# Double-width SBUF tiles for the split activations, one 512-column matmul stream in the up blocks, and a re-divided block pool

A Trainium2 kernel in Tile, reviewed for correctness before it was run.

## The reference

~~~python
import jax, jax.numpy as jnp
from jax import lax
import numpy as np
D_MODEL = 1024
BATCH = 1
SEQ = 512
DEPTH = 1
CHUNK = 128
RET_HEADS = 4
RET_DK = 128
RET_DV = 256
RET_QK_W = RET_HEADS * RET_DK
RET_V_W = RET_HEADS * RET_DV
SGU_GROUPS = 4
SGU_W = 1024
SGU_GW = SGU_W // SGU_GROUPS
D_FF = 2816
CONV_W = 3
ROPE_BASE = 10000.0
EPS = 1e-6
IN_SPLITS = (RET_QK_W, RET_QK_W, RET_V_W, RET_V_W, SGU_W, SGU_W, D_MODEL, D_MODEL)
IN_W = sum(IN_SPLITS)
kernel_name = "hybrid_retention_sgu_convffn_block"
def _rmsnorm(x, g):
    xf = x.astype(jnp.float32)
    y = xf * lax.rsqrt(jnp.mean(xf * xf, axis=-1, keepdims=True) + EPS)
    return (y * g.astype(jnp.float32)).astype(x.dtype)
def _layernorm(x, g=None, b=None):
    xf = x.astype(jnp.float32)
    mu = jnp.mean(xf, axis=-1, keepdims=True)
    var = jnp.mean(jnp.square(xf - mu), axis=-1, keepdims=True)
    y = (xf - mu) * lax.rsqrt(var + EPS)
    if g is not None:
        y = y * g.astype(jnp.float32) + b.astype(jnp.float32)
    return y.astype(x.dtype)
def _rotary(t):
    S, d = t.shape[1], t.shape[-1]
    half = d // 2
    inv_freq = 1.0 / (ROPE_BASE ** (jnp.arange(half, dtype=jnp.float32) / half))
    ang = jnp.arange(S, dtype=jnp.float32)[:, None] * inv_freq[None, :]
    cos = jnp.cos(ang)[None, :, None, :].astype(t.dtype)
    sin = jnp.sin(ang)[None, :, None, :].astype(t.dtype)
    t1, t2 = t[..., :half], t[..., half:]
    return jnp.concatenate([t1 * cos - t2 * sin, t1 * sin + t2 * cos], axis=-1)
def _to_chunks(t):
    B, S, H, d = t.shape
    return t.reshape(B, S // CHUNK, CHUNK, H, d).transpose(0, 3, 1, 2, 4)
def _from_chunks(t):
    B, H, N, C, d = t.shape
    return t.transpose(0, 2, 3, 1, 4).reshape(B, N * C, H, d)
def _retention_one_direction(q, k, v, log_gamma, strict):
    dt = q.dtype
    idx = jnp.arange(CHUNK, dtype=jnp.float32)
    diff = idx[:, None] - idx[None, :]
    mask = (diff > 0) if strict else (diff >= 0)
    lg = log_gamma[:, None, None]
    dmat = jnp.where(mask[None], jnp.exp(jnp.where(mask, diff, 0.0)[None] * lg), 0.0)
    s = jnp.einsum('bhncd,bhnmd->bhncm', q, k) * dmat[None, :, None].astype(dt)
    intra = jnp.einsum('bhncm,bhnme->bhnce', s, v)
    zeta = jnp.exp((CHUNK - 1.0 - idx)[None, :] * log_gamma[:, None]).astype(dt)
    xi = jnp.exp((idx + 1.0)[None, :] * log_gamma[:, None]).astype(dt)
    decay_c = jnp.exp(CHUNK * log_gamma).astype(dt)[None, :, None, None]
    kv = jnp.einsum('bhnmd,bhnme->nbhde', k, v * zeta[None, :, None, :, None])
    def step(state, kv_n):
        return decay_c * state + kv_n, state
    _, r_prev = lax.scan(step, jnp.zeros_like(kv[0]), kv)
    cross = jnp.einsum('bhncd,nbhde->bhnce', q * xi[None, :, None, :, None], r_prev)
    return intra + cross
def _retention_branch(q, k, v, g, ret_decay_logit, w_ret_o):
    B, S, _ = q.shape
    q = _rotary(q.reshape(B, S, RET_HEADS, RET_DK))
    k = _rotary(k.reshape(B, S, RET_HEADS, RET_DK)) * (RET_DK ** -0.5)
    v = v.reshape(B, S, RET_HEADS, RET_DV)
    log_gamma = jax.nn.log_sigmoid(ret_decay_logit.astype(jnp.float32))
    fwd = _retention_one_direction(_to_chunks(q), _to_chunks(k), _to_chunks(v), log_gamma[0], False)
    qb, kb, vb = (jnp.flip(t, axis=1) for t in (q, k, v))
    bwd = _retention_one_direction(_to_chunks(qb), _to_chunks(kb), _to_chunks(vb), log_gamma[1], True)
    o = _from_chunks(fwd) + jnp.flip(_from_chunks(bwd), axis=1)
    o = _layernorm(o).reshape(B, S, RET_V_W)
    return (o * jax.nn.silu(g)) @ w_ret_o
def _sgu_branch(u, sv, sgu_ln_g, sgu_ln_b, w_spatial, b_spatial, w_sgu_o):
    B, S, _ = u.shape
    u = jax.nn.gelu(u)
    sv = _layernorm(jax.nn.gelu(sv), sgu_ln_g, sgu_ln_b)
    svc = sv.reshape(B, S // CHUNK, CHUNK, SGU_GROUPS, SGU_GW)
    mixed = jnp.einsum('gpq,bnqgc->bnpgc', w_spatial, svc) + b_spatial.T[None, None, :, :, None]
    y = u * mixed.reshape(B, S, SGU_W)
    return y @ w_sgu_o
def _conv_gated_mlp(h, w_up, conv_w, conv_b, w_down):
    hid = h @ w_up
    c = hid.shape[-1]
    hid = lax.conv_general_dilated(
        hid, conv_w.reshape(CONV_W, 1, c), window_strides=(1,),
        padding=((CONV_W // 2, CONV_W // 2),),
        dimension_numbers=('NWC', 'WIO', 'NWC'), feature_group_count=c) + conv_b
    a, b = jnp.split(hid, 2, axis=-1)
    return (jax.nn.gelu(a) * b) @ w_down
def setup_inputs(seed: int = 0) -> dict:
    key = jax.random.key(seed)
    ks = jax.random.split(key, 20)
    f32 = jnp.float32
    nrm = lambda k, shape, s: jax.random.normal(k, shape, f32) * s
    gamma0 = 1.0 - 2.0 ** (-5.0 - np.arange(RET_HEADS, dtype=np.float32))
    logit0 = jnp.asarray(np.log(gamma0) - np.log1p(-gamma0), f32)
    return {
        "x": nrm(ks[0], (BATCH, SEQ, D_MODEL), 1.0),
        "g_pre_mix": 1.0 + nrm(ks[1], (D_MODEL,), 0.05),
        "w_in": nrm(ks[2], (D_MODEL, IN_W), D_MODEL ** -0.5),
        "ret_decay_logit": logit0[None, :] + nrm(ks[3], (2, RET_HEADS), 0.1),
        "sgu_ln_g": 1.0 + nrm(ks[4], (SGU_W,), 0.05),
        "sgu_ln_b": nrm(ks[5], (SGU_W,), 0.02),
        "w_spatial": nrm(ks[6], (SGU_GROUPS, CHUNK, CHUNK), CHUNK ** -0.5),
        "b_spatial": nrm(ks[7], (SGU_GROUPS, CHUNK), 0.02),
        "w_ret_o": nrm(ks[8], (RET_V_W, D_MODEL), RET_V_W ** -0.5),
        "w_sgu_o": nrm(ks[9], (SGU_W, D_MODEL), SGU_W ** -0.5),
        "w_out": nrm(ks[10], (D_MODEL, D_MODEL), D_MODEL ** -0.5),
        "g_post_mix": 1.0 + nrm(ks[11], (D_MODEL,), 0.05),
        "g_pre_ffn": 1.0 + nrm(ks[12], (D_MODEL,), 0.05),
        "w_up": nrm(ks[13], (D_MODEL, 2 * D_FF), D_MODEL ** -0.5),
        "conv_w": nrm(ks[14], (CONV_W, 2 * D_FF), CONV_W ** -0.5),
        "conv_b": nrm(ks[15], (2 * D_FF,), 0.02),
        "w_down": nrm(ks[16], (D_FF, D_MODEL), D_FF ** -0.5),
        "g_post_ffn": 1.0 + nrm(ks[17], (D_MODEL,), 0.05),
    }
def reference(x, g_pre_mix, w_in, ret_decay_logit, sgu_ln_g, sgu_ln_b, w_spatial, b_spatial,
              w_ret_o, w_sgu_o, w_out, g_post_mix, g_pre_ffn, w_up, conv_w, conv_b, w_down,
              g_post_ffn):
    for _ in range(DEPTH):
        h = _rmsnorm(x, g_pre_mix)
        proj = h @ w_in
        q, k, v, g, u, sv, a_ret, a_sgu = jnp.split(proj, list(np.cumsum(IN_SPLITS)[:-1]), axis=-1)
        y_ret = _retention_branch(q, k, v, g, ret_decay_logit, w_ret_o)
        y_sgu = _sgu_branch(u, sv, sgu_ln_g, sgu_ln_b, w_spatial, b_spatial, w_sgu_o)
        merged = jax.nn.sigmoid(a_ret) * y_ret + jax.nn.sigmoid(a_sgu) * y_sgu
        x = x + _rmsnorm(merged @ w_out, g_post_mix)
        h2 = _rmsnorm(x, g_pre_ffn)
        x = x + _rmsnorm(_conv_gated_mlp(h2, w_up, conv_w, conv_b, w_down), g_post_ffn)
    return x
_drawn_inputs = setup_inputs
def setup_inputs(seed=0):
    import zlib
    import numpy as np
    out = dict(_drawn_inputs(seed))
    spreads = {}
    factors = {'sgu_ln_b': 4.193, 'b_spatial': 4.633, 'conv_b': 3.396}
    for name, (base, spread) in spreads.items():
        noise = np.random.default_rng([zlib.crc32(name.encode()), seed]).standard_normal(out[name].shape)
        drawn = base * np.exp(spread * noise) if base else spread * noise
        out[name] = __import__('jax').numpy.asarray(drawn.astype(out[name].dtype))
    for name, factor in factors.items():
        out[name] = (out[name] * factor).astype(out[name].dtype)
    return out
~~~

## The kernel before

This version passed the check below.

Parts that the change does not touch are left out, as marked.

~~~python
from contextlib import ExitStack
import numpy as np
import concourse.bass as bass
import concourse.tile as tile
from concourse import mybir
from concourse.masks import make_identity
from concourse._compat import with_exitstack
F32 = mybir.dt.float32
F32R = mybir.dt.float32r
AF = mybir.ActivationFunctionType
ALU = mybir.AluOpType
P = 128
D = 1024
S = 512
NT = S // P
KD = D // P
DFF = 2816
NF = DFF // P
H = 4
DK = 128
DV = 256
EPS = 1e-6
NW = 146
U0, GATE0, GATE1 = 32, 40, 72
LOOK = 4
NBLK = 76
WARM = 18
RES_OUT = 6
DOWN0 = NW - NF
DP = 9
WHOLE = NF - 2 * DP
EAGER = 7
UP0 = DOWN0 - 2 * NF
EARLY = 4
COUPLES = [(i, i + 1) for i in range(4, 20, 2)]
PRE, LNG, LNB = 0, 8, 16
CW, CB = 24, 24 + 3 * 2 * NF
DEC = CB + 2 * NF
NPAR = DEC + 8
@with_exitstack
def tile_block(ctx: ExitStack, tc, xT, x, wall, par, cs, wsp, bsp, gpost, gpre, gffn, out):
    nc = tc.nc
    sb = ctx.enter_context(tc.tile_pool(name="sb", bufs=1))
    pp = ctx.enter_context(tc.tile_pool(name="pp", bufs=8, space=bass.MemoryType.PSUM))
    dp_ = ctx.enter_context(tc.tile_pool(name="dp", bufs=1, space=bass.MemoryType.DRAM))
    uid = [0]
    def nm(s):
        uid[0] += 1
        return f"{s}_{uid[0]}"
    def blk(dt=F32, n="blk", shape=(P, S)):
        return sb.tile(list(shape), dt, tag="blk", bufs=NBLK, name=nm(n))
    def tmp(n="tmp", shape=(P, S)):
        return sb.tile(list(shape), F32, tag="tmp", bufs=6, name=nm(n))
    def halves(n):
        return [blk(n=n), blk(n=n)]
    def small(n, w, bufs=2):
        return sb.tile([P, w], F32, tag=n, bufs=bufs, name=nm(n))
    def ps(shape=(P, S)):
        return pp.tile(list(shape), F32, tag="ps", name=nm("ps"))
    def const(n, shape):
        return sb.tile(list(shape), F32, tag=n, bufs=1, name=n)
    def copy(o, i):
        nc.scalar.activation(out=o, in_=i, func=AF.Copy)
    def as32(t):
        return t.bitcast(F32)
    def split(hi, lo, src):
        copy(hi, src)
        nc.vector.tensor_sub(lo, src, as32(hi))
    RES1 = NW - 22 - 44
    RES0 = RES1 - RES_OUT
    FORMS = ("B11", "B21", "T1", "T2", "T3", "T4", "B22")
    units = []
    i = 0
    while i < NW:
        pair = [(f, i) for f in FORMS]
        if U0 <= i < GATE0:
            units += pair
            i += 2
        elif GATE0 <= i < GATE1:
# ... lines 80 to 86 left out
        elif i == DOWN0:
            for _ in range(2):
                pairs = [[("q", i + j), ("t", i + j)] for j in range(DP)]
                whole = [[("blk", i + DP)], [("blk", i + DP + 1)]]
                for u in pairs[:4] + whole[:1] + pairs[4:6] + whole[1:] + pairs[6:] if i == DOWN0 else pairs + whole:
                    units += u
                i += DP + WHOLE // 2
        else:
            units.append(("blk", i))
            i += 1
    w_ready, w_pos, w_held, w_raw = {}, [0, 0], [0], {}
    def raw_tile():
        return sb.tile([P, 1024], F32, tag="raw", bufs=4, name=nm("raw"))
    def slot(n, at=0, w=1024):
        return sb.tile([P, 1088], F32R, tag="w4", bufs=9, name=nm(n))[:, at : at + w]
    def w_block(i):
        raw = raw_tile() if i else raw0
        resident = RES0 <= i < RES1
        if i > 0:
            nc.sync.dma_start(raw, wall[i])
        if resident:
            hi, lo = [], []
            for c in range(2):
                h_, l_ = blk(F32R, "wh"), blk(F32R, "wl")
                split(h_, l_, raw[:, c * S : (c + 1) * S])
                hi.append(h_)
                lo.append(l_)
        else:
            hi, lo = (slot("wh", 16), slot("wl", 48)) if i >= DOWN0 else (
                (slot("wh", 48), slot("wl", 16)) if i >= UP0 else (slot("wh"), slot("wl"))
            )
            if i == 0:
                pieces = [slice(0, P), slice(P, S), slice(S, 2 * S)]
                for f in pieces:
                    if f.start:
                        nc.sync.dma_start(raw[:, f], wall[i, :, f])
                    (nc.vector.tensor_copy if f.start == 0 else copy)(hi[:, f], raw[:, f])
                for f in pieces:
                    nc.vector.tensor_sub(lo[:, f], raw[:, f], as32(hi[:, f]))
            else:
                split(hi, lo, raw)
        return hi, lo
    def w_form(form, i):
        if form == "B11":
# ... lines 131 to 134 left out
            w_raw["B22"], w_raw["B21"] = b[:, :S], b[:, S:]
        elif form == "T1":
            t = raw_tile()
            w_raw["T1"], w_raw["T2"], w_raw["T3"], w_raw["T4"] = t[:, :S], t[:, S:], w_raw["B12"], t[:, S:]
            nc.vector.tensor_add(w_raw["T1"], w_raw["B11"], w_raw["B12"])
            nc.vector.tensor_add(w_raw["T3"], w_raw["B12"], w_raw["B22"])
            nc.gpsimd.tensor_tensor(out=w_raw["T2"], in0=w_raw["T1"], in1=w_raw["B22"], op=ALU.add)
        elif form == "T4":
            nc.gpsimd.tensor_tensor(out=w_raw["T4"], in0=w_raw["T2"], in1=w_raw["B21"], op=ALU.add)
        w = slot("wf", 0, 1088)
        hi, lo = w[:, S + 48 : 2 * S + 48], w[:, 16 : S + 16]
        split(hi, lo, w_raw[form])
        return hi, lo
    def w_down(form, i):
        if form == "q":
            raw = w_raw["q"] = raw_tile()
            nc.sync.dma_start(raw, wall[i])
            raw = raw[:, : 3 * 256]
        else:
            b, raw = w_raw["q"], raw_tile()
            two = "p (n c) -> p n c"
            nc.vector.tensor_tensor(
                out=raw[:, :512].rearrange(two, n=2), in0=b[:, :512].rearrange(two, n=2),
                in1=b[:, None, 768:].to_broadcast([P, 2, 256]), op=ALU.add,
            )
            nc.vector.tensor_add(raw[:, 512:768], raw[:, :256], b[:, 256:512])
            nc.vector.tensor_add(raw[:, 768:], raw[:, 512:768], b[:, 512:768])
        w = 768 if form == "q" else 1024
        hi, lo = slot("dh", 16, w), slot("dl", 48, w)
        split(hi, lo, raw)
        return hi, lo
    def w_unit(u):
        return w_block(u[1]) if u[0] == "blk" else (w_down if u[0] in "qt" else w_form)(*u)
    def w_size(u):
        return 2 if u[0] in ("blk", "q", "t") else 1
    def w_next():
        u = units[w_pos[1]]
        w_ready[w_pos[1]] = w_unit(u)
        w_pos[1] += 1
        return w_size(u)
    def w_get(look=LOOK):
        i = w_pos[0]
        w_pos[0] += 1
        room = 2 * look + (2 if w_size(units[i]) == 2 else 0)
        n = sum(w_size(u) for u in units[i : w_pos[1]])
        while w_pos[1] < len(units) and (w_pos[1] <= i or n + w_size(units[w_pos[1]]) <= max(room, 9 if look == LOOK else 0)):
            n += w_next()
        return w_ready.pop(i)
    def mm3(o, ah, al, bh, bl, start, stop):
        nc.tensor.matmul(o, ah, bh, start=start, stop=False)
        nc.tensor.matmul(o, ah, bl, start=False, stop=False)
        nc.tensor.matmul(o, al, bh, start=False, stop=stop)
    part = const("part", [P, NPAR + 16])[:, :NPAR]
    nc.scalar.dma_start(part, par)
    raw0 = raw_tile()
    nc.scalar.dma_start(raw0[:, 0:P], wall[0, :, 0:P])
    wact = const("wact", [P, 16])
    warm = blk(n="warm", shape=(P, P))
    nc.vector.memset(warm, 0.0)
    w16 = warm.bitcast(mybir.dt.bfloat16)
    copy(wact, warm[:, 0:16])
    def col(i):
        return part[:, i : i + 1]
    xh, xl, xg = [], [], {}
    def load_x(k):
        t = tmp("xT")
        nc.sync.dma_start(t, xT[k])
        h_, l_ = blk(F32R, "xh"), blk(F32R, "xl")
        nc.scalar.activation(out=h_, in_=t, func=AF.Copy, scale=col(PRE + k))
        xh.append(h_)
        xl.append(l_)
        return t
    def x_low(k, t):
        nc.vector.scalar_tensor_tensor(
            out=xl[k], in0=t, scalar=col(PRE + k), in1=as32(xh[k]), op0=ALU.mult, op1=ALU.subtract
        )
    def x_scaled(k, t):
        xg[k] = blk(n="xg")
        nc.scalar.activation(out=xg[k], in_=t, func=AF.Copy, scale=col(PRE + k))
    hold = raw_tile()
    nc.vector.memset(hold[:, 0:16], 0.0)
    qk = [ps() for _ in range(8)]
    for _ in range(WARM):
        nc.tensor.matmul(qk[7][:, 0 : 2 * P], w16[:, 0:P], w16, start=True, stop=True)
    xts = []
    for k in range(KD):
        xt = load_x(k)
        xts.append(xt)
        if k:
            x_low(k, xt)
        if k == 2:
            copy(hold[:, 0:16], as32(xl[1])[:, 0:16])
        wh, wl = w_get(1 if k < 4 else LOOK)
        if k == 0:
            x_low(k, xt)
            for half in range(2):
                for a, b in ((wh, xh), (wl, xh), (wh, xl)):
                    for m in range(4 * half, 4 * half + 4):
                        nc.tensor.matmul(
                            qk[m], a[:, m * P : (m + 1) * P], b[0], start=a is wh and b is xh, stop=False
                        )
            continue
        if k > 1 and (k - 2) % 4 < 2:
            x_scaled(k - 2, xts[k - 2])
        for m in range(8):
            c = slice(m * P, (m + 1) * P)
            mm3(qk[m], wh[:, c], wl[:, c], xh[k], xl[k], False, k == KD - 1)
    T0, T1 = slice(0, 256), slice(256, 512)
    forms = {n: [] for n in ("S1", "S2", "S3", "S4")}
    def x_forms(k, a=None, b=None, forms=forms):
        a, b = a or xg[k], b or xg[k + 4]
        s_ = blk(n="xs")
        nc.vector.tensor_sub(s_[:, T0], a[:, T1], b[:, T1])
        nc.vector.tensor_sub(s_[:, T1], s_[:, T0], a[:, T0])
        nc.vector.tensor_sub(a[:, T0], a[:, T0], a[:, T1])
        nc.vector.tensor_add(a[:, T1], b[:, T0], s_[:, T1])
        for names, s_ in (("S1", "S2"), s_), (("S3", "S4"), a):
            h_, l_ = blk(F32R, "sh"), blk(F32R, "sl")
            split(h_, l_, s_)
            for n, t in zip(names, (T0, T1)):
                forms[n].append((h_[:, t], l_[:, t]))
    ident = const("ident", [P, P])
    make_identity(nc, ident)
    ones = const("ones", [P, P])
    nc.gpsimd.memset(ones, 1.0)
    wst = blk(n="wst")
    nhalf = const("nhalf", [P, 16])
    nc.gpsimd.memset(nhalf, -0.5)
# ... lines 263 to 301 left out
    v.tensor_scalar(out=lg[:, 4:8], in0=lg[:, 4:8], scalar1=-1.0, scalar2=None, op0=ALU.mult)
    raw = []
    for m in range(8):
        t = blk(n="qkraw")
        if m % 2:
            nc.vector.tensor_copy(t, qk[m])
        else:
            copy(t, qk[m])
        raw.append(t)
    rb = ps()
    for t in range(NT):
        nc.tensor.matmul(
            rb[:, t * P : (t + 1) * P],
            rstd[:, t : t + 1].to_broadcast([P, P]),
            ident,
            start=True,
            stop=True,
        )
    rbc = blk(n="rbc")
    copy(rbc, rb)
    copy(wst[:, 0:1], rbc[:, 0:1])
    cosr, sinr = halves("cs")
    nc.sync.dma_start(cosr, cs[0])
# ... lines 325 to 327 left out
    def iota(o, pattern, base, mult):
        nc.gpsimd.iota(
            o, pattern=pattern, base=base, channel_multiplier=mult,
            allow_small_or_imprecise_dtypes=True,
        )
    (dp, dn), (xp, xn) = halves("dd"), halves("xx")
# ... lines 334 to 447 left out
    def values(h, sm, st):
        nh, e = h // 2, slice((h % 2) * DV, (h % 2 + 1) * DV)
        xh_, xl_ = hd[h][2]
        for n2 in range(2):
            o = ps()
            for nn in range(2):
                n = 2 * n2 + nn
                oo = o[:, nn * DV : (nn + 1) * DV]
                for i in range(2):
                    c = slice(i * 256 + nn * P, i * 256 + (nn + 1) * P)
                    t = 2 * n2 + i
                    mm3(oo, sm[n2][0][:, c], sm[n2][1][:, c], vh[t, nh][:, e], vl[t, nh][:, e],
                        i == 0, False)
                c = slice(n * P, (n + 1) * P)
                d = slice((1 - n2) * DV, (2 - n2) * DV)
                mm3(oo, xh_[:, c], xl_[:, c], st[0][:, d], st[1][:, d], False, True)
            for nn in range(2):
                n = 2 * n2 + nn
# ... lines 466 to 470 left out
                v.bn_aggr(out=mv[:, n, h, :], in_=bs)
                copy(o_sb[n, nh][:, e], oo)
        rsqrt(orstd[:, h, :], mv[:, :, h, 1], 1.0, NT)
        for n in range(NT):
# ... lines 475 to 503 left out
    ogh, ogl = [], []
    def transposed(src, hi, lo):
        for f in range(4):
            p = ps()
            for t in range(NT):
                nc.tensor.transpose(p[:, t * P : (t + 1) * P], src[t][:, f * P : (f + 1) * P], ident)
            h_, l_ = blk(F32R, "gh"), blk(F32R, "gl")
            split(h_, l_, p)
            hi.append(h_)
            lo.append(l_)
    def g_evac(acc, nh):
        for t in range(NT):
# ... lines 516 to 540 left out
    g_evac(acc, 1)
    def f_block(ah, al, n, between=None):
        wh, wl = w_get()
        o = ps()
        for k in range(n):
            if between and k == n // 2:
                between()
            c = slice(k * P, (k + 1) * P)
            mm3(o, wh[:, c], wl[:, c], ah[k], al[k], k == 0, k == n - 1)
        return o
    def x_act(k, t):
        return xh[k][:, t], xl[k][:, t]
    class Pair:
        def __init__(self, func, alloc, act=x_act, forms=forms, scale=None):
            self.func, self.t, self.scale = func, [alloc(), alloc()], scale
            self.act, self.forms = act, forms
            self.b = [ps() for _ in range(3)]
        def product(self, b, act, first, w=None):
            wh, wl = w or w_get()
            o = self.b[b][:, T0]
            for k in range(4):
                c = slice(k * P, (k + 1) * P)
                h_, l_ = act(k)
                for n, (w_, a_) in enumerate(((wh, h_), (wh, l_), (wl, h_))):
                    nc.tensor.matmul(
                        o, w_[:, c], a_, start=first and k == n == 0, stop=k == 3 and n == 2,
                        skip_group_check=True,
                    )
            return o
# ... lines 570 to 573 left out
        def part1(self):
            c0, c1 = self.t
            o = self.product(0, self.x(0, T0), True)
            copy(c0[:, T0], o)
            o = self.product(1, self.x(4, T0), True)
            v.tensor_add(c0[:, T0], o, c0[:, T0])
            self.product(2, self.s("S1"), True)
            o = self.product(0, self.s("S2"), False)
            copy(c1[:, T0], o)
            if self.scale is not None:
                v.tensor_mul(c0[:, T0], c0[:, T0], self.scale[:, T0])
        def part2(self):
            c0, c1 = self.t
            o = self.product(0, self.s("S3"), False)
            copy(c1[:, T1], o)
            v.tensor_sub(c1[:, T1], self.b[2][:, T0], c1[:, T1])
            self.w = w_get(), w_get()
        def part3(self):
            c0, c1 = self.t
            o = self.product(0, self.x(4, T1), False, self.w[0])
            if self.scale is None:
                copy(c0[:, T1], o)
            else:
                v.tensor_mul(c0[:, T1], o, self.scale[:, T1])
                nc.scalar.activation(out=c0, in_=c0, func=self.func)
            o = self.product(2, self.s("S4"), False, self.w[1])
            v.tensor_sub(c1[:, T0], o, c1[:, T0])
            if self.scale is not None:
                v.tensor_mul(c1, c1, self.scale)
                nc.scalar.activation(out=c1, in_=c1, func=self.func)
    nc.sync.dma_start(wst, wsp)
    bst = blk(n="bst")
    nc.gpsimd.dma_start(bst, bsp.rearrange("g p -> (g p)")[None, :].to_broadcast([P, S]))
    rw = ps()
    nc.tensor.matmul(rw, ones, wst, start=True, stop=True)
    rws = blk(n="rws")
    copy(rws, rw)
    uT, late = [], None
    for j in range(KD // 2):
        p = Pair(AF.Gelu_apprx_tanh, lambda: blk(n="u"), scale=rbc)
        p.part1()
        if late:
            late.part3()
        p.part2()
        late = p
        uT += p.t
    yh, yl = [], []
    def mix(j):
        gs = slice((j // 2) * P, (j // 2 + 1) * P)
        add = tmp("add", (P, P))
        v.scalar_tensor_tensor(
            out=add, in0=rws[:, gs], scalar=col(LNB + j), in1=bst[:, gs],
            op0=ALU.mult, op1=ALU.add,
        )
        o = ps()
        for t in range(NT):
            nc.tensor.matmul(
                o[:, t * P : (t + 1) * P],
                svz[t, j // 4][:, (j % 4) * P : (j % 4 + 1) * P],
                wst[:, gs],
                start=True,
                stop=True,
            )
        m = tmp("mix")
        v.scalar_tensor_tensor(
            out=m.rearrange("p (t q) -> p t q", t=NT),
            in0=o.rearrange("p (t q) -> p t q", t=NT),
            scalar=col(LNG + j),
            in1=add[:, None, :].to_broadcast([P, NT, P]),
            op0=ALU.mult,
            op1=ALU.add,
# ... lines 645 to 647 left out
        split(h_, l_, uT[j])
        yh.append(h_)
        yl.append(l_)
    def gated_pair(ah, al, late=None):
        p = Pair(AF.Sigmoid, lambda: tmp("sig"), scale=rbc)
        p.part1()
        if late:
            late.part3()
        o = [f_block(ah, al, KD)]
        p.part2()
        o.append(f_block(ah, al, KD, p.part3))
        return zip(o, p.t)
    r = []
    for j in range(KD // 2):
        for o, t in gated_pair(ogh, ogl, late if j == 0 else None):
            b = blk(n="r")
            v.tensor_mul(b, o, t)
            r.append(b)
        mix(2 * j)
        mix(2 * j + 1)
    mh, ml = [], []
    for j in range(KD // 2):
        for i, (o, t) in enumerate(gated_pair(yh, yl)):
            v.tensor_mul(t, o, t)
            nc.gpsimd.tensor_tensor(out=t, in0=t, in1=r[2 * j + i], op=ALU.add)
            h_, l_ = blk(F32R, "mh"), blk(F32R, "ml")
            split(h_, l_, t)
            mh.append(h_)
            ml.append(l_)
    def bcast(src, n):
        t = halves(n)
# ... lines 679 to 681 left out
    class Down:
        def __init__(self, ah, al, nk, res):
            self.a, self.nk, self.res = (ah, al), nk, res
            self.acc = [[ps(), ps()] for _ in range(NT)]
            for k in range(nk - res):
                wh, wl = w_get()
                for t in range(NT):
                    for n in range(2):
                        f = slice(n * S, (n + 1) * S)
                        self.mms(t, k, n, wh[:, f], wl[:, f])
            self.held = [w_get() for _ in range(res)]
        def mms(self, t, k, n, bh, bl):
            c = slice(t * P, (t + 1) * P)
            ah, al = self.a[0][k][:, c], self.a[1][k][:, c]
            o = self.acc[t][n]
            nc.tensor.matmul(o, ah, bh, start=k == 0, stop=False)
            nc.tensor.matmul(o, ah, bl, start=False, stop=False)
            nc.tensor.matmul(o, al, bh, start=False, stop=k == self.nk - 1)
        def finish(self, t, n):
            for i, (wh, wl) in enumerate(self.held):
                self.mms(t, self.nk - self.res + i, n, wh[n], wl[n])
            return self.acc[t][n]
    def mean_square(q, i, p):
        j = tmp("junk")
        nc.scalar.activation(out=j, in_=p, func=AF.Square, scale=D ** -0.5, accum_out=q[:, i : i + 1])
    def row_scale(q):
        s_, o = small("qs", 1, 4), small("qr", 1, 4)
        v.scalar_tensor_tensor(
            out=s_, in0=q[:, 0:1], scalar=EPS, in1=q[:, 1:2], op0=ALU.add, op1=ALU.add
        )
        nc.gpsimd.tensor_tensor(out=o, in0=s_, in1=nhalf[:, 0:1], op=ALU.pow)
        return o
    gpm, gpf = bcast(gpost, "gpm"), bcast(gpre, "gpr")
    h2h, h2l, h2r = ([[blk(dt, n) for _ in range(4)] for _ in range(2)]
                     for dt, n in ((F32R, "h2h"), (F32R, "h2l"), (F32, "h2r")))
    x1 = [[dp_.tile([P, S], F32, tag=f"x1_{t}{n}", name=f"x1_{t}{n}") for n in range(2)] for t in range(NT)]
    def norms(t, acc):
        xt = halves("x1")
        for n in range(2):
            nc.sync.dma_start(xt[n], x[t, :, n * S : (n + 1) * S])
        q = small("q", 2, 4)
        for n in range(2):
            mean_square(q, n, acc[n])
        sc = row_scale(q)
        q = small("q", 2, 4)
        for n in range(2):
            z = tmp("z")
            v.scalar_tensor_tensor(
                out=z, in0=acc[n], scalar=sc, in1=gpm[n], op0=ALU.mult, op1=ALU.mult
            )
            v.tensor_add(xt[n], xt[n], z)
            mean_square(q, n, xt[n])
            nc.gpsimd.dma_start(x1[t][n], xt[n])
        sc = row_scale(q)
        zs = []
        for n in range(2):
            z = tmp("xn")
            v.scalar_tensor_tensor(
                out=z, in0=xt[n], scalar=sc, in1=gpf[n], op0=ALU.mult, op1=ALU.mult
            )
            zs.append(z)
        return zs
    two = "p (i n) -> p i n"
    def turn(t, zs):
        g, c = t // 2, slice((t % 2) * P, (t % 2 + 1) * P)
        for n in range(2):
            p = ps()
            for f in range(4):
                nc.tensor.transpose(p[:, f * P : (f + 1) * P], zs[n][:, f * P : (f + 1) * P], ident)
            for i in range(2):
                hi, lo, raw = (h[g][2 * n + i].rearrange(two, i=2)[:, :, c] for h in (h2h, h2l, h2r))
                pf = p[:, 2 * i * P : 2 * (i + 1) * P].rearrange(two, i=2)
                copy(hi, pf)
                copy(raw, pf)
                v.tensor_sub(lo, pf, as32(hi))
    def h2(k, t):
        f = slice((k % 2) * 256, (k % 2 + 1) * 256)
        g = t.start // 256
        return h2h[g][k // 2][:, f], h2l[g][k // 2][:, f]
    h2forms = {n: [None] * 4 for n in ("S1", "S2", "S3", "S4")}
    def h2_parts(n, i, src):
        h_, l_ = blk(F32R, "sh"), blk(F32R, "sl")
        split(h_, l_, src)
        for j in range(2):
            f = slice(j * 256, (j + 1) * 256)
            h2forms[n][2 * i + j] = h_[:, f], l_[:, f]
    def h2_sums(i):
        a0, b0, a1, b1 = h2r[0][i], h2r[0][i + 2], h2r[1][i], h2r[1][i + 2]
        v.tensor_sub(b1, a1, b1)
        v.tensor_sub(a1, a0, a1)
        v.tensor_sub(a0, b1, a0)
        v.tensor_add(b0, b0, a0)
        for n, t in zip(("S1", "S2", "S3", "S4"), (b1, a0, a1, b0)):
            h2_parts(n, i, t)
    def h2_block(w, o, q):
        wh, wl = w
        for k in range(KD):
            c = slice(k * P, (k + 1) * P)
            mm3(o[:, q], wh[:, c], wl[:, c], *h2(k, q), k == 0, k == KD - 1)
    def up_block(between=None):
        w, o = w_get(), ps()
        h2_block(w, o, T0)
        if between:
            between()
        h2_block(w, o, T1)
        return o
    early_w, early_o = [], []
    def early(e, q):
        if q == 0:
            early_w.append(w_get(1))
            early_o.append(ps())
        h2_block(early_w[e], early_o[e], (T0, T1)[q])
    dn_ = Down(mh, ml, KD, RES_OUT)
    zs = {}
    for t in range(NT):
        acc = [dn_.finish(t, 0)]
        if t > 1:
            turn(t - 2, zs[t - 2])
        acc.append(dn_.finish(t, 1))
        zs[t] = norms(t, acc)
    early(0, 0)
    turn(2, zs[2])
    for e in range(1, EARLY):
        early(e, 0)
    turn(3, zs[3])
    for e in range(EARLY):
        early(e, 1)
    gp, dforms = [], []
    def conv(o, m):
        c = tmp("cv")
        nc.scalar.activation(
            out=c, in_=o, func=AF.Identity, scale=col(CW + 3 * m + 1), bias=col(CB + m)
        )
        v.scalar_tensor_tensor(
            out=c[:, 1:S], in0=o[:, 0 : S - 1], scalar=col(CW + 3 * m), in1=c[:, 1:S],
            op0=ALU.mult, op1=ALU.add,
        )
        v.scalar_tensor_tensor(
            out=c[:, 0 : S - 1], in0=o[:, 1:S], scalar=col(CW + 3 * m + 2), in1=c[:, 0 : S - 1],
            op0=ALU.mult, op1=ALU.add,
        )
        return c
    def gated(ca, cb):
        nc.scalar.activation(out=ca, in_=ca, func=AF.Gelu_apprx_tanh)
        gp.append(blk(n="gp"))
        v.tensor_mul(gp[-1], ca, cb)
    def two_parts(t):
        h_, l_ = blk(F32R, "fh"), blk(F32R, "fl")
        split(h_, l_, t)
        return h_, l_
    def down_forms(j):
        a, b = gp[2 * j], gp[2 * j + 1]
        first = blk(F32R, "fa")
        split(first[:, T0], first[:, T1], a[:, T0])
        s_ = blk(n="fs")
        v.tensor_sub(s_[:, T0], a[:, T1], b[:, T1])
        v.tensor_sub(s_[:, T1], s_[:, T0], a[:, T0])
        v.tensor_sub(a[:, T0], a[:, T0], a[:, T1])
        v.tensor_add(a[:, T1], b[:, T0], s_[:, T1])
        bh, bl = two_parts(b)
        sh, sl = two_parts(s_)
        th, tl = two_parts(a)
        dforms.append({
            "A11": (first[:, T0], first[:, T1]), "A12": (bh[:, T0], bl[:, T0]), "A22": (bh[:, T1], bl[:, T1]),
            "S1": (sh[:, T0], sl[:, T0]), "S2": (sh[:, T1], sl[:, T1]),
            "S3": (th[:, T0], tl[:, T0]), "S4": (th[:, T1], tl[:, T1]),
        })
    def tile_done(i, o):
        gated(*(conv(t, 2 * i + s_) for s_, t in enumerate(o)))
        if i < COUPLES[-1][1]:
            if i in (7, 11, 13, 17):
                down_forms(len(dforms))
        elif len(dforms) < EAGER:
            down_forms(len(dforms))
    couples = dict(COUPLES)
    i = 0
    while i < NF:
        if i in couples:
            p = Pair(None, lambda: tmp("c"), h2, h2forms)
            p.part1()
            o = [up_block()]
            p.part2()
            o.append(up_block(p.part3))
            tile_done(i, p.t)
            tile_done(i + 1, o)
            i += 2
        else:
            o = []
            for e in (2 * i, 2 * i + 1):
                o.append(early_o[e] if e < EARLY else up_block())
            if i < 2:
                h2_sums(i)
# ... lines 874 to 876 left out
    UNITS = (("q", 0, "A11"), ("q", 2, "A12"), ("q", 1, "S4"), ("t", 0, "S1"), ("t", 2, "S2"), ("t", 1, "S3"), ("t", 3, "A22"))
    M1, M2, M3, M5, M6, M7, M4, M8 = range(8)
    whole = []
    def products(m, j, steps={}):
        for n, (unit, at, act) in enumerate(UNITS):
            if n in (0, 3):
                wh, wl = w_get()
            if j == 0:
                m[n] = ps()
            f = slice(at * 256, (at + 1) * 256)
            ah, al = dforms[j][act]
            for t in range(2):
                c = slice(t * P, (t + 1) * P)
                o = m[n][:, t * 256 : (t + 1) * 256]
                for i, (a_, w_) in enumerate(((ah, wh), (ah, wl), (al, wh))):
                    nc.tensor.matmul(
                        o, a_[:, c], w_[:, f], start=j == t == i == 0,
                        stop=j == DP - 1 and i == 2 and n not in (M2, M3, M4), skip_group_check=True,
                    )
            steps.get(n, lambda: None)()
    def add_whole(m, t, g, w, last=False):
        wh, wl = w
        c = slice(t * P, (t + 1) * P)
        for n, b in enumerate(((M2, M3), (M4, M8))[t // 2]):
            o = m[b][:, (t % 2) * 256 : (t % 2 + 1) * 256]
            for k in range(2):
                f = slice(k * S + n * 256, k * S + (n + 1) * 256)
                ah, al = whole[2 * g + k]
                for i, (a_, w_) in enumerate(((ah, wh), (ah, wl), (al, wh))):
                    nc.tensor.matmul(
                        o, a_[:, c], w_[:, f], start=b == M8 and t == 2 and g == k == i == 0,
                        stop=last and k == 1 and i == 2, skip_group_check=True,
                    )
    m = {}
    m[M8] = ps()
    late = list(range(EAGER, DP))
    c11, c12, c21, c22 = c4 = [blk(n="c") for _ in range(4)]
    e1, e3, uu, yy = tmp("e1"), tmp("e3"), tmp("uu"), tmp("yy")
    def after6():
        v.tensor_add(uu, m[M6], e1)
        v.tensor_sub(c12, m[M5], uu)
        v.tensor_add(c12, c12, e3)
    def after7():
        v.tensor_add(e1, m[M7], uu)
        v.tensor_sub(yy, m[M5], e1)
        v.tensor_add(c22, c22, yy)
    steps = {
        M1: lambda: copy(e1, m[M1]),
        M2: lambda: v.tensor_add(c11, m[M2], e1),
        M3: lambda: copy(e3, m[M3]),
        M6: after6, M7: after7,
        M4: lambda: v.tensor_add(c21, m[M4], e1),
    }
    for j in range(DP):
        if j < WHOLE:
            whole.append(two_parts(gp[2 * DP + j]))
        if j % 2 and late:
            down_forms(late.pop(0))
        products(m, j, steps if j == DP - 1 else {})
        if j in (3, 5):
            w = w_get()
            for t in range(NT):
                add_whole(m, t, j // 2 - 1, w, j == 5)
            if j == 5:
                copy(c22, m[M8])
    gpf = bcast(gffn, "gpf")
    qn = [small("q", 4, 4) for _ in range(NT)]
    zg = []
    def first_share(t):
        zg.append(blk(n="zg"))
        for i in range(2):
            src = c4[2 * (t // 2) + i][:, (t % 2) * 256 : (t % 2 + 1) * 256]
            j = tmp("junk")
            nc.scalar.activation(out=j[:, :256], in_=src, func=AF.Square, scale=D ** -0.5, accum_out=qn[t][:, 2 + i : 3 + i])
            v.tensor_mul(zg[t][:, i * 256 : (i + 1) * 256], src, gpf[0][:, i * 256 : (i + 1) * 256])
        v.tensor_add(qn[t][:, 0:1], qn[t][:, 2:3], qn[t][:, 3:4])
    m = {}
    e1, uu, xx, yy = (blk(n="e") for _ in range(4))
    def after6():
        v.tensor_add(uu, m[M6], e1)
        v.tensor_sub(xx, m[M5], uu)
    def after7():
        v.tensor_add(uu, m[M7], uu)
        v.tensor_sub(yy, m[M5], uu)
    steps = {M1: lambda: copy(e1, m[M1]), M6: after6, M7: after7}
    for j in range(DP):
        products(m, j, steps if j == DP - 1 else {})
        if 1 < j < 2 + NT:
            first_share(j - 2)
    ww = [w_get(), w_get()]
    m[M8] = ps()
    for t in (0, 2, 1, 3):
        xt = halves("x1")
# ... lines 970 to 974 left out
        for i, (b, e) in enumerate((((M2, e1), (M3, xx)), ((M4, uu), (M8, yy)))[t // 2]):
            f = slice((t % 2) * 256, (t % 2 + 1) * 256)
            v.tensor_add(z[:, i * 256 : (i + 1) * 256], m[b][:, f], e[:, f])
        mean_square(qn[t], 1, z)
        v.tensor_mul(zs_, z, gpf[1])
        sc = row_scale(qn[t])
        zt = (zg[t], zs_)
        for i, (a, b) in enumerate(((0, 512), (512, 768), (768, 1024)) if t == NT - 1 else ((0, 512), (512, 1024))):
            f = slice(a % S, a % S + b - a)
            o = zt[a // S][:, f]
            v.scalar_tensor_tensor(
# ... lines 986 to 1011 left out
def _quads(a):
    b = a.reshape(DP, 2, P, 2, 256)
    return np.concatenate([b[:, 0, :, 0], b[:, 1, :, 1], b[:, 1, :, 0], b[:, 0, :, 1]], -1)
def _down(a):
    r = 2 * DP * P
    return np.concatenate([
        p for n in range(2) for c in [a[:, n * S : (n + 1) * S]]
# ... lines 1019 to 1028 left out
def kernel(**inputs):
# ... lines 1030 to 1055 left out
    arrays = {
        "xT": x.T.reshape(KD, P, S),
        "x": x.reshape(NT, P, D),
        "wall": wall,
# ... lines 1060 to 1067 left out
    arrays = {n: np.ascontiguousarray(a) for n, a in arrays.items()}
    nc = bacc.Bacc("TRN2", target_bir_lowering=False, num_devices=1, dynamic_dma_scratch_size=2048)
    args = [
        nc.dram_tensor(n, a.shape, mybir.dt.from_np(a.dtype), kind="ExternalInput").ap()
        for n, a in arrays.items()
    ]
    o = nc.dram_tensor("out", (NT, P, D), F32, kind="ExternalOutput").ap()
    with tile.TileContext(nc) as tc:
        tile_block(tc, *args, o)
    r = run_bass_kernel_spmd(nc, [arrays], core_ids=[0])
    return r.results[0]["out"].reshape(1, S, D)
~~~

## The change

The change moves 16 of the 76 `blk` tiles into a new tag `two` of eight 4 KB tiles. These hold first the split x, then the split h2, and last part of the late down-projection operands. With both token halves of h2 in one tile, `up_block` can stream all 512 columns with one matmul per operand pair instead of two passes of 256. The row sums of the spatial weights move behind the first part of the first U pair, so the tensor engine need not wait for the `wst` load. Total SBUF use stays the same.

~~~diff
--- before.py
+++ after.py
@@ -22,9 +22,9 @@
 EPS = 1e-6
 NW = 146
 U0, GATE0, GATE1 = 32, 40, 72
 LOOK = 4
-NBLK = 76
+NBLK = 60
 WARM = 18
 RES_OUT = 6
 DOWN0 = NW - NF
 DP = 9
@@ -48,8 +48,10 @@
         uid[0] += 1
         return f"{s}_{uid[0]}"
     def blk(dt=F32, n="blk", shape=(P, S)):
         return sb.tile(list(shape), dt, tag="blk", bufs=NBLK, name=nm(n))
+    def two(dt=F32R, n="two"):
+        return sb.tile([P, 2 * S], dt, tag="two", bufs=8, name=nm(n))
     def tmp(n="tmp", shape=(P, S)):
         return sb.tile(list(shape), F32, tag="tmp", bufs=6, name=nm(n))
     def halves(n):
         return [blk(n=n), blk(n=n)]
@@ -194,13 +196,15 @@
     w16 = warm.bitcast(mybir.dt.bfloat16)
     copy(wact, warm[:, 0:16])
     def col(i):
         return part[:, i : i + 1]
-    xh, xl, xg = [], [], {}
+    xh, xl, xp2, xg = [], [], [], {}
     def load_x(k):
         t = tmp("xT")
         nc.sync.dma_start(t, xT[k])
-        h_, l_ = blk(F32R, "xh"), blk(F32R, "xl")
+        if k % 2 == 0:
+            xp2.append((two(n="xh"), two(n="xl")))
+        h_, l_ = (a[:, k % 2 * S : (k % 2 + 1) * S] for a in xp2[-1])
         nc.scalar.activation(out=h_, in_=t, func=AF.Copy, scale=col(PRE + k))
         xh.append(h_)
         xl.append(l_)
         return t
@@ -603,18 +607,21 @@
                 nc.scalar.activation(out=c1, in_=c1, func=self.func)
     nc.sync.dma_start(wst, wsp)
     bst = blk(n="bst")
     nc.gpsimd.dma_start(bst, bsp.rearrange("g p -> (g p)")[None, :].to_broadcast([P, S]))
-    rw = ps()
-    nc.tensor.matmul(rw, ones, wst, start=True, stop=True)
     rws = blk(n="rws")
-    copy(rws, rw)
+    def row_sums():
+        rw = ps()
+        nc.tensor.matmul(rw, ones, wst, start=True, stop=True)
+        copy(rws, rw)
     uT, late = [], None
     for j in range(KD // 2):
         p = Pair(AF.Gelu_apprx_tanh, lambda: blk(n="u"), scale=rbc)
         p.part1()
         if late:
             late.part3()
+        else:
+            row_sums()
         p.part2()
         late = p
         uT += p.t
     yh, yl = [], []
@@ -711,10 +718,11 @@
         )
         nc.gpsimd.tensor_tensor(out=o, in0=s_, in1=nhalf[:, 0:1], op=ALU.pow)
         return o
     gpm, gpf = bcast(gpost, "gpm"), bcast(gpre, "gpr")
-    h2h, h2l, h2r = ([[blk(dt, n) for _ in range(4)] for _ in range(2)]
-                     for dt, n in ((F32R, "h2h"), (F32R, "h2l"), (F32, "h2r")))
+    four = "p (g i n) -> p g i n"
+    h2h, h2l = ([two(n=n).rearrange(four, g=2, i=2) for _ in range(4)] for n in ("h2h", "h2l"))
+    h2r = [[blk(n="h2r") for _ in range(4)] for _ in range(2)]
     x1 = [[dp_.tile([P, S], F32, tag=f"x1_{t}{n}", name=f"x1_{t}{n}") for n in range(2)] for t in range(NT)]
     def norms(t, acc):
         xt = halves("x1")
         for n in range(2):
@@ -740,25 +748,23 @@
                 out=z, in0=xt[n], scalar=sc, in1=gpf[n], op0=ALU.mult, op1=ALU.mult
             )
             zs.append(z)
         return zs
-    two = "p (i n) -> p i n"
     def turn(t, zs):
         g, c = t // 2, slice((t % 2) * P, (t % 2 + 1) * P)
         for n in range(2):
             p = ps()
             for f in range(4):
                 nc.tensor.transpose(p[:, f * P : (f + 1) * P], zs[n][:, f * P : (f + 1) * P], ident)
             for i in range(2):
-                hi, lo, raw = (h[g][2 * n + i].rearrange(two, i=2)[:, :, c] for h in (h2h, h2l, h2r))
-                pf = p[:, 2 * i * P : 2 * (i + 1) * P].rearrange(two, i=2)
+                hi, lo = (h[2 * n + i][:, g, :, c] for h in (h2h, h2l))
+                raw = h2r[g][2 * n + i].rearrange("p (i n) -> p i n", i=2)[:, :, c]
+                pf = p[:, 2 * i * P : 2 * (i + 1) * P].rearrange("p (i n) -> p i n", i=2)
                 copy(hi, pf)
                 copy(raw, pf)
                 v.tensor_sub(lo, pf, as32(hi))
     def h2(k, t):
-        f = slice((k % 2) * 256, (k % 2 + 1) * 256)
-        g = t.start // 256
-        return h2h[g][k // 2][:, f], h2l[g][k // 2][:, f]
+        return tuple(h[k // 2][:, t.start // 256, k % 2] for h in (h2h, h2l))
     h2forms = {n: [None] * 4 for n in ("S1", "S2", "S3", "S4")}
     def h2_parts(n, i, src):
         h_, l_ = blk(F32R, "sh"), blk(F32R, "sl")
         split(h_, l_, src)
@@ -778,13 +784,15 @@
         for k in range(KD):
             c = slice(k * P, (k + 1) * P)
             mm3(o[:, q], wh[:, c], wl[:, c], *h2(k, q), k == 0, k == KD - 1)
     def up_block(between=None):
-        w, o = w_get(), ps()
-        h2_block(w, o, T0)
-        if between:
-            between()
-        h2_block(w, o, T1)
+        (wh, wl), o = w_get(), ps()
+        for k in range(KD):
+            if between and k == KD // 2:
+                between()
+            c = slice(k * P, (k + 1) * P)
+            ah, al = (h[k // 2][:, :, k % 2] for h in (h2h, h2l))
+            mm3(o.rearrange("p (g n) -> p g n", g=2), wh[:, c], wl[:, c], ah, al, k == 0, k == KD - 1)
         return o
     early_w, early_o = [], []
     def early(e, q):
         if q == 0:
@@ -824,10 +832,14 @@
     def gated(ca, cb):
         nc.scalar.activation(out=ca, in_=ca, func=AF.Gelu_apprx_tanh)
         gp.append(blk(n="gp"))
         v.tensor_mul(gp[-1], ca, cb)
-    def two_parts(t):
-        h_, l_ = blk(F32R, "fh"), blk(F32R, "fl")
+    def two_parts(t, wide=False):
+        if wide:
+            w = two(n="fw")
+            h_, l_ = w[:, :S], w[:, S:]
+        else:
+            h_, l_ = blk(F32R, "fh"), blk(F32R, "fl")
         split(h_, l_, t)
         return h_, l_
     def down_forms(j):
         a, b = gp[2 * j], gp[2 * j + 1]
@@ -837,11 +849,11 @@
         v.tensor_sub(s_[:, T0], a[:, T1], b[:, T1])
         v.tensor_sub(s_[:, T1], s_[:, T0], a[:, T0])
         v.tensor_sub(a[:, T0], a[:, T0], a[:, T1])
         v.tensor_add(a[:, T1], b[:, T0], s_[:, T1])
-        bh, bl = two_parts(b)
-        sh, sl = two_parts(s_)
-        th, tl = two_parts(a)
+        bh, bl = two_parts(b, j >= EAGER)
+        sh, sl = two_parts(s_, j >= EAGER)
+        th, tl = two_parts(a, j >= EAGER)
         dforms.append({
             "A11": (first[:, T0], first[:, T1]), "A12": (bh[:, T0], bl[:, T0]), "A22": (bh[:, T1], bl[:, T1]),
             "S1": (sh[:, T0], sl[:, T0]), "S2": (sh[:, T1], sl[:, T1]),
             "S3": (th[:, T0], tl[:, T0]), "S4": (th[:, T1], tl[:, T1]),
@@ -928,9 +940,9 @@
         M4: lambda: v.tensor_add(c21, m[M4], e1),
     }
     for j in range(DP):
         if j < WHOLE:
-            whole.append(two_parts(gp[2 * DP + j]))
+            whole.append(two_parts(gp[2 * DP + j], j > 1))
         if j % 2 and late:
             down_forms(late.pop(0))
         products(m, j, steps if j == DP - 1 else {})
         if j in (3, 5):
~~~

## The check

The check is the build for the chip, then a run in the instruction-level simulator with its race detector on. The run must end, and the outputs must be finite and agree with the reference within bounds. The ways it can end:

A. it passes
B. a data race: two accesses to the same memory (SBUF, PSUM or DRAM) that nothing orders, a PSUM bank conflict among them
C. a semaphore race: a wait that different increments can meet, or an increment or clear that is not ordered with a wait and can change what the wait sees
D. deadlock or hang: instructions wait on each other for ever, whether the build finds the cycle, the simulator stops, or the run times out
E. NaN or inf turns up in an output or on the way
F. wrong values: finite, but they differ from the reference by more than the check allows
G. a read of memory that was never written or still holds another tile's data, or an access out of bounds
H. the build refuses the kernel: no space, an operand or instruction that the hardware rules do not allow, or a check of the builder such as low-precision accumulation
I. the chip stops the program with an error

## The review, before the run

**Space.** 60 × 2 KB + 8 × 4 KB = 152 KB, the same as 76 × 2 KB. SBUF capacity is unaffected.

**Layout of h2.** Viewed as `"p (g i n) -> p g i n"`, a tile has n = 256. `turn` writes `[:, g, :, c]`, which is [P, 2, 128] and matches `pf`. Feature block k = 4n + 2i + inner lands in tile k//2 at index k%2, and `h2` and `up_block` both read it there. `early(e, 0)` reads only g = 0, which turns 0 and 1 have written.

**Matmul in `up_block`.** The moving operand is [P, 2, 256] and the output is one 2 KB bank. That is within the 512-column, one-bank limit on the Trainium skill's TensorE page. `between()` is `part3`, which writes other banks, so the open group keeps its bits.

**x tiles.** `xh[k]` and `xl[k]` are now slices. Bitcast, matmul and `scalar_tensor_tensor` already take slices elsewhere.

**`row_sums`.** It takes one bank beside the pair's three, and `rws` is written long before `mix` reads it. Safe.

**The name `two`.** The string of that name in the outer function is removed, and the one in `w_down` is local.

**Slots of `two`.** There are 8 for x, free after the last gated pair. Then 8 for h2, free after the last up block. Then 3 + 1 + 1 + 3 = 8 for the tail. The tag never needs a ninth slot.

**Slots of `blk`, now 60.** While x or h2 is live, the rest has the same room as before, 76 − 16. The gaps between those phases need counting.

- Last gated pair: forms 16, yh/yl 16, mh/ml 12, r 2, rbc 1, and two prefetched resident blocks 8, in all 55.
- `Down` and norms: resident 24, mh/ml 16, gains 4, x1 at most 8, first h2r 4, in all at most 56.
- `down_forms(6)` after tile 21: the peak is 58, and it ends at 57. That is `gp[14]` to `gp[21]` (8) plus seven sets of 7 tiles (49).

**First down loop.** This is the place that deserves the least trust. Every set in `dforms` is read again in the second `products` loop, and every `whole` tile is read again after it. None of these can go early.

- j = 0: `two_parts(gp[18], False)` adds 2 and frees 1, giving 58.
- j = 1: `two_parts(gp[19], False)` gives 60 at its peak, then 59.
- j = 1: `down_forms(7)` runs. `first = blk(F32R, "fa")` is number 60. `s_ = blk(n="fs")` is number 61, and there are 60 slots.

The occupants at that moment are 49 in sets 0–6, 4 in `whole[0..1]`, `gp[14..17]`, `gp[20..21]`, and the new `first`.

Can other work free one of them before `s_` is written?

- `gp[14]` and `gp[15]` are read by the subtractions that write `s_` or read it.
- `gp[16]` and `gp[17]` wait for `down_forms(8)`, whose own `blk` tiles come after `s_` in the tag.
- `gp[20]` and `gp[21]` are released by `two_parts(..., j > 1)`, which writes `two` tiles. In that tag they come after `sh, sl = two_parts(s_, j >= EAGER)`, which needs `s_`. Tiles of one tag are first written in code order, so they cannot overtake.
- Sets 0–6 wait for the second pass. That pass needs PSUM banks, and the first pass holds the seven banks of its products until j = 8, which needs set 7 and so `s_`.

The cycle is closed. The old version had 76 slots at this point and ample slack. The 16 block-equivalents now in `two` are idle here but cannot serve `s_`. Making the first two whole blocks wide (j < 2) would have kept the count below 60.

**Races, semaphores, numerics.** Tile orders every conflicting access in this kernel. The split arithmetic and the per-element accumulation order are the same.

The remaining doubt is an error of one in the count, or a release in the few lines not shown.

A 0.16, B 0.01, C 0.01, D 0.75, E 0.01, F 0.02, G 0.01, H 0.03, I 0.00.

Forecast: D.

## The result

The version deadlocked.

~~~text
DeadlockException: Deadlock detected!
Tile fs_1262_7368 (needed by I-7369, InstTensorTensor from kernel.py::849) is waiting for a slot of tag 'blk' of pool 'sb' (bufs=60); all of that tag's slots are held by fa_1049_6184, fa_1086_6414, fa_1152_6854, fa_1189_7075, fa_1208_7170, fa_1227_7265, fa_1261_7365, fa_983_5744, fh_1051_6192, fh_1053_6196, fh_1055_6200, fh_1088_6422, fh_1090_6426, fh_1092_6430, fh_1154_6862, fh_1156_6866, fh_1158_6870, fh_1191_7083, fh_1193_7087, fh_1195_7091, fh_1210_7178, fh_1212_7182, fh_1214_7186, fh_1229_7273, fh_1231_7277, fh_1233_7281, fh_1244_7294, fh_1259_7361, fh_985_5752, fh_987_5756, fh_989_5760,  [cut]
Tile dl_1308_7742 (needed by I-7744, InstTensorTensor from kernel.py::70) is waiting for a slot of tag 'w4' of pool 'sb' (bufs=9); all of that tag's slots are held by dh_1298_7653, dh_1301_7685, dh_1304_7709, dh_1307_7741, dl_1299_7654, dl_1302_7686, dl_1305_7710, wh_1295_7629, wl_1296_7630.
Tile raw_1318_7874 (needed by I-7875, InstTensorTensor from kernel.py::158) is waiting for a slot of tag 'raw' of pool 'sb' (bufs=4); all of that tag's slots are held by raw_1306_7737, raw_1309_7794, raw_1312_7818, raw_1315_7850.
If the tiles on a line above must be live at the same time, raise bufs= for their tag or give some of them another tag.
  line 1087, in kernel: with tile.TileContext(nc) as tc:
~~~

## The repair

A later version passed the same check. Against the failing version:

~~~diff
--- before.py
+++ after.py
@@ -934,22 +934,22 @@
         v.tensor_add(c22, c22, yy)
     steps = {
         M1: lambda: copy(e1, m[M1]),
         M2: lambda: v.tensor_add(c11, m[M2], e1),
         M3: lambda: copy(e3, m[M3]),
         M6: after6, M7: after7,
         M4: lambda: v.tensor_add(c21, m[M4], e1),
     }
     for j in range(DP):
+        if j % 2 and late:
+            down_forms(late.pop(0))
         if j < WHOLE:
             whole.append(two_parts(gp[2 * DP + j], j > 1))
-        if j % 2 and late:
-            down_forms(late.pop(0))
         products(m, j, steps if j == DP - 1 else {})
         if j in (3, 5):
             w = w_get()
             for t in range(NT):
                 add_whole(m, t, j // 2 - 1, w, j == 5)
             if j == 5:
                 copy(c22, m[M8])
     gpf = bcast(gffn, "gpf")
     qn = [small("q", 4, 4) for _ in range(NT)]
~~~

## Why

**The fault.** The change gives `blk` 60 slots (`NBLK = 60`) and moves 16 slots' worth of space to the tag `two`. In the first down loop, trip j = 1 asks for 61 `blk` tiles at once. The cause is the order of two statements there: `whole.append(two_parts(gp[2 * DP + j], j > 1))` comes before `down_forms(late.pop(0))`.

**The count.** Before the loop, seven sets of seven tiles (49) and `gp[14]` to `gp[21]` (8) hold 57 slots.

- j = 0: `fh` and `fl` for `gp[18]` add two, and `gp[18]` goes: 58.
- j = 1: `fh` and `fl` for `gp[19]` reach 60, and `gp[19]` goes: 59.
- j = 1, `down_forms(7)`: `first` takes slot 60, and `s_` finds none.

The message agrees. The waiter is `fs_1262_7368` at line 849, which by the diff's hunk header is `v.tensor_sub(s_[:, T0], a[:, T1], b[:, T1])`. The printed holders include eight `fa` tiles (sets 0–6 and the new `fa_1261`) and 23 `fh` tiles (21 of the sets, two of `whole`). With 23 matching `fl` tiles, six slots remain, which fits `gp[14..17]`, `gp[20]` and `gp[21]`. That last part is counted, because the list is cut.

**Why nothing is released.** In code order the waiter comes after all its holders were written, but before the reads that would free them.

- `gp[14]` and `gp[15]` are read by the lines that write `s_`.
- `gp[16]` and `gp[17]` wait for `down_forms(8)`, whose `blk` tiles come after `s_`.
- `gp[20]` and `gp[21]` are freed by wide `whole` tiles. In tag `two` these come after `sh, sl = two_parts(s_, j >= EAGER)`.
- Sets 0–6 and `whole[0..1]` are read again in the second pass, which needs banks the first pass holds.

The first pass stops at `add_whole` after j = 5. It reads `whole[2]` and `whole[3]`, which are among those blocked `two` tiles.

**The other two lines are consequences.** Count the names created after `fs_1262`, with `w_get` holding five units, the one it returns included. Then `wh_1295` and `wl_1296` are the second whole weight block, the one that this `add_whole` reads. Behind it come `q` and `t` units up to `dl_1308`, which finds all nine `w4` slots taken. The same count makes `raw_1318` a later `t` unit. These tiles are queued behind that `add_whole`, which itself waits behind `fs_1262`, so more `w4` or `raw` slots would not help.

**The repair.** It swaps the two statements, so `down_forms` runs first. At j = 1 the count goes from 58 through `first` (59) to `s_` (60), which just fits. Then `gp[14]`, `gp[15]` and `s_` go, leaving 57. `whole[1]` raises it to 59 and ends at 58. At j = 3, `down_forms(8)` peaks at 59. The tag `two` still needs 3 + 1 + 3 + 1 = 8.

This is a cure: the demand itself falls to the supply. But no slot is spare at the peak. The repair consists of the swap alone. The wide `up_block`, the new h2 layout, the x slices and `row_sums` are unchanged in the version that passed, so they do not by themselves make the check fail.

**Not settled.** Whether making the first two `whole` blocks wide instead would also pass was not run. Keeping 76 `blk` slots beside the new tag would not fit: 152 + 32 KB, with 12 for `tmp`, 16 for `raw` and 38 for `w4`, make 250 KB per partition, and the Trainium skill's SBUF page gives 224.

## On a chip

The fault does no harm on a chip, because the builder raises `DeadlockException` at `with tile.TileContext(nc) as tc:` and no program is produced. This rests on the tool message; the shortage is one of slot assignment at build time.

## The review in hindsight

The review was right. The deciding step was the trip-by-trip count in the first down loop, ending with "is number 61, and there are 60 slots", with every holder named and the next readers of all but the new `first` checked. The message names the same tile, at the line that first writes it.

One link is looser than it could be. The review says the first pass holds its banks "until j = 8, which needs set 7 and so `s_`". That closes the cycle, but the matmuls stop sooner. `add_whole` at trip j = 5 uses `g = j // 2 - 1 = 1` and reads `whole[2]` and `whole[3]`. The review had itself shown that these tiles are stuck behind `sh` in tag `two`. The held `wh_1295` and `wl_1296` fit this earlier stop.

Its alternative remedy, wide tiles for `j < 2`, does stay below 60 by the same count, but has not been run. The repair that passed kept the tile kinds and swapped the two statements.

## What to carry to other kernels

When slots move from one tag to another, recount the smaller tag through every later phase, also where the moved tiles are idle: slots of another tag cannot serve a waiter. Count at each first write in code order, with the tiles that a second pass will read kept live. If the peak is one too high, look for a statement that releases more than it takes and see whether it can go first, as in the swap here: neither statement may depend on the other, and its own peak must fit. In a deadlock message with several lines, compare creation numbers: here the earliest waiter was the cause, and the weight tiles were queued behind it.
